# A change to a kernel

A Trainium2 kernel in Tile. Each change is traced through the code before it is run; then its result is given, and at the end why.

## The inputs

From the reference program:

~~~python
D_MODEL = 1024
BATCH = 1
SEQ = 256
DEPTH = 2
GRID_W = 64
CTX_LEN = 256
EPS = 1e-6
N_MOD = 6
N_BRANCH = 3
GLA_HEADS = 4
GLA_DK = 64
GLA_DV = 128
GLA_RANK = 16
GLA_TAU = 16.0
GLA_CHUNK = 64
GLA_SCALE = GLA_DK ** -0.5
FNET_GROUPS = 4
FNET_GROUP_W = 128
SWA_HEADS = 8
SWA_KV_HEADS = 2
SWA_HEAD_DIM = 64
SWA_GROUP = SWA_HEADS // SWA_KV_HEADS
WINDOW = 128
ROPE_BASE = 10000.0
AXIS_DIM = SWA_HEAD_DIM // 2
MOE_GROUPS = 4
MOE_EXPERTS_PER_GROUP = 4
MOE_EXPERTS = MOE_GROUPS * MOE_EXPERTS_PER_GROUP
MOE_TOPK = 2
D_EXPERT = 512
GLA_QK_W = GLA_HEADS * GLA_DK
GLA_V_W = GLA_HEADS * GLA_DV
FNET_W = FNET_GROUPS * FNET_GROUP_W
SWA_Q_W = SWA_HEADS * SWA_HEAD_DIM
SWA_KV_W = SWA_KV_HEADS * SWA_HEAD_DIM
IN_SIZES = [GLA_QK_W, GLA_V_W, SWA_KV_W, SWA_KV_W, GLA_QK_W, GLA_V_W, FNET_W, SWA_Q_W, N_BRANCH * D_MODEL]
IN_COLS = sum(IN_SIZES)
kernel_name = "hybrid_gla_fourier_swa_hmoe_dit"
_drawn_inputs = setup_inputs
def setup_inputs(seed: int = 0) -> dict:
    key = jax.random.key(seed)
    ks = jax.random.split(key, 24)
    D = D_MODEL
    def nrm(k, shape, s):
        return jax.random.normal(k, shape, jnp.float32) * s
    return {
        'x': nrm(ks[0], (BATCH, SEQ, D), 1.0),
        'c': nrm(ks[1], (BATCH, D), 1.0),
        'ctx': nrm(ks[2], (BATCH, CTX_LEN, D), 1.0),
        'c_ctx': nrm(ks[3], (D,), 1.0),
        'w_ada': nrm(ks[4], (DEPTH, D, N_MOD * D), 0.5 * D ** -0.5),
        'b_ada': nrm(ks[5], (DEPTH, N_MOD * D), 0.02),
        'g_mix': 1.0 + nrm(ks[6], (DEPTH, D), 0.05),
        'g_ffn': 1.0 + nrm(ks[7], (DEPTH, D), 0.05),
        'w_in': nrm(ks[8], (DEPTH, D, IN_COLS), D ** -0.5),
        'w_decay_down': nrm(ks[9], (DEPTH, 2, D, GLA_RANK), D ** -0.5),
        'w_decay_up': nrm(ks[10], (DEPTH, 2, GLA_RANK, GLA_QK_W), GLA_RANK ** -0.5),
        'b_decay': nrm(ks[11], (DEPTH, 2, GLA_QK_W), 0.5),
        'g_gla': 1.0 + nrm(ks[12], (DEPTH, GLA_DV), 0.05),
        'sink': nrm(ks[13], (DEPTH, SWA_HEADS), 0.5),
        'w_pa': nrm(ks[14], (DEPTH, GLA_V_W, D), GLA_V_W ** -0.5),
        'w_pb': nrm(ks[15], (DEPTH, FNET_W, D), FNET_W ** -0.5),
        'w_pc': nrm(ks[16], (DEPTH, SWA_Q_W, D), SWA_Q_W ** -0.5),
        'w_out': nrm(ks[17], (DEPTH, D, D), D ** -0.5),
        'w_router_group': nrm(ks[18], (DEPTH, D, MOE_GROUPS), D ** -0.5),
        'w_router_expert': nrm(ks[19], (DEPTH, D, MOE_EXPERTS), D ** -0.5),
        'w1': nrm(ks[20], (DEPTH, MOE_EXPERTS, D, D_EXPERT), D ** -0.5),
        'w3': nrm(ks[21], (DEPTH, MOE_EXPERTS, D, D_EXPERT), D ** -0.5),
        'w2': nrm(ks[22], (DEPTH, MOE_EXPERTS, D_EXPERT, D), D_EXPERT ** -0.5),
        'g_final': 1.0 + nrm(ks[23], (D,), 0.05),
    }
def setup_inputs(seed=0):
    import zlib
    import numpy as np
    out = dict(_drawn_inputs(seed))
    spreads = {}
    factors = {'g_gla': 5.601, 'sink': 37.416}
    for name, (base, spread) in spreads.items():
        noise = np.random.default_rng([zlib.crc32(name.encode()), seed]).standard_normal(out[name].shape)
        drawn = base * np.exp(spread * noise) if base else spread * noise
        out[name] = __import__('jax').numpy.asarray(drawn.astype(out[name].dtype))
    for name, factor in factors.items():
        out[name] = (out[name] * factor).astype(out[name].dtype)
    return out
~~~

## The kernel

This version passes the check below. Parts that the changes do not touch are left out, as marked.

~~~python
from contextlib import ExitStack
from itertools import chain
import numpy as np
import concourse.bass as bass
import concourse.tile as tile
from concourse import mybir
F32 = mybir.dt.float32
F32R = mybir.dt.float32r
BF = mybir.dt.bfloat16
I32 = mybir.dt.int32
U8 = mybir.dt.uint8
AF = mybir.ActivationFunctionType
OP = mybir.AluOpType
AX = mybir.AxisListType
PSUM = bass.MemoryType.PSUM
DRAM = bass.MemoryType.DRAM
P = 128
D = 1024
KD = 8
SEQ = 256
EPS = 1e-6
NE = 16
CAP = (128, 96)
RING = (6, 6)
ONCE = (0, 2)
AHEADG = 2
ROWS = ("0w123w", "w01w")
FE = 512
NCOL = 5888
C_KA, C_VA, C_KC, C_VC, C_QA, C_RA, C_UB, C_QC, C_G = 0, 256, 768, 896, 1024, 1280, 1792, 2304, 2816
LEVELS = [64, 32, 16, 8, 4, 2, 1, 0]
NEG = -1.0e30
BIGI = 4096.0
V_BADA, V_GMIX, V_GGLA, V_BDEC = 0, 16, 24, 25
# ... lines 35 to 84 left out
def ts(i, n):
    return slice(i * n, (i + 1) * n)
class Net:
    def __init__(self, tc, io, ctx, dbg):
        self.tc, self.io, self.ctx, self.dbg = tc, io, ctx, dbg
        self.nc = tc.nc
    def dump(self, name, ap):
        if name in self.dbg:
            self.nc.sync.dma_start(self.dbg[name], ap)
    def pool(self, stack, name, bufs=1, space=None, side=None):
        kw = {} if space is None else {"space": space}
        if space is not DRAM:
            kw["reuse_waits"] = "tile"
        if side is not None:
            kw["side"] = side
        return stack.enter_context(self.tc.tile_pool(name=name, bufs=bufs, **kw))
    def setup(self):
# ... lines 102 to 108 left out
        self.ident = kp.tile([P, P], F32, name="ident")
        nc.scalar.dma_start(self.ident, io["k_ident"])
        self.zero = kp.tile([P, P], F32, name="zero")
        nc.gpsimd.memset(self.zero, 0.0)
        self.nhalf = kp.tile([P, 16], F32, name="nhalf")
        nc.vector.memset(self.nhalf, -0.5)
        self.x = kp.tile([P, 4, D], F32, name="x")
        self.pri, self.hold, self.later, self.pre = None, [], [], None
        self.modd = [self.dr.tile([4, 2, D], F32, name=f"modd{l}") for l in range(2)]
    def setup_late(self):
        nc, io, kp = self.nc, self.io, self.kp
        def ld(name, key, shape, dt=F32):
            t = kp.tile(shape, dt, name=name)
            nc.sync.dma_start(t, io[key])
            return t
# ... lines 124 to 126 left out
        self.lmask = kp.tile([P, len(LEVELS) - 1, P], U8, name="lmask")
        self.iota = ld("iota", "k_iota", [P, P])
        self.small = ld("small", "k_small", [P, 32])
        self.sink = kp.tile([P, 2, 8], F32, name="sink")
        nc.sync.dma_start(self.sink, io["sink"].rearrange("l h -> (l h)").partition_broadcast(P)
                          .rearrange("p (l h) -> p l h", l=2))
        self.identb = kp.tile([P, P], BF, name="identb")
        nc.vector.tensor_copy(self.identb, self.ident)
        self.onesb = kp.tile([P, P], BF, name="onesb")
        nc.vector.memset(self.onesb, 1.0)
        self.trilb = kp.tile([P, P], BF, name="trilb")
        self.wmask = kp.tile([P, 2, SEQ], BF, name="wmask")
        self.iotab = kp.tile([P, P], BF, name="iotab")
# ... lines 140 to 142 left out
        tr = tp.tile([P, P], F32, name="tr")
        nc.sync.dma_start(tr, io["k_tril"])
        nc.vector.tensor_copy(self.trilb, tr)
        lm = tp.tile([P, len(LEVELS) - 1, P], F32, name="lm")
        nc.sync.dma_start(lm, io["k_lmask"])
        nc.vector.tensor_copy(self.lmask, lm)
        wm = tp.tile([P, 2, SEQ], F32, name="wm")
# ... lines 150 to 152 left out
    def psum(self, tag, bufs):
        return self.ps.tile([P, 512], F32, name=tag, tag=tag, bufs=bufs)
    def pA(self):
        return self.psum("pa", 2)
    def pF(self):
        return self.psum("pf", 1)
    def c1(self):
        return self.psum("c1", 2)
    def c2(self):
        return self.psum("c2", 2)
    def c3(self):
        return self.psum("c3", 1)
    def mm3s(self, out, ops):
        mm = self.nc.tensor.matmul
        for i, (lh, ll, rh, rl) in enumerate(ops):
            mm(out, lh, rh, start=(i == 0), stop=False)
            mm(out, lh, rl, start=False, stop=False)
        for i, (lh, ll, rh, rl) in enumerate(ops):
            mm(out, ll, rh, start=False, stop=(i == len(ops) - 1))
    def mm3(self, out, lh, ll, rh, rl, start, stop):
        mm = self.nc.tensor.matmul
        mm(out, lh, rh, start=start, stop=False)
        mm(out, lh, rl, start=False, stop=False)
        self.mm = mm(out, ll, rh, start=False, stop=stop)
    def wload(self, src, k, c, t=None):
        t = self.raw.tile([P, 2048], F32, name="wraw") if t is None else t
        v = t[:, :k * c].rearrange("p (k c) -> p k c", k=k)
        self.wd = self.nc.sync.dma_start(v, src.rearrange("(k p) c -> p k c", p=P))
        return v
    def held(self):
        so = ExitStack()
        for i in self.hold:
            so.enter_context(self.tc.issue_after(i.ins))
        return so
    def split(self, v, a, b, n=1):
        nc = self.nc
        so = self.held()
        h = self.hl.tile([P, 1024], F32R, name="whi")
        l = self.hl.tile([P, 1024], F32R, name="wlo")
# ... lines 192 to 199 left out
    def evict_hl(self, hi, lo, src):
        self.nc.scalar.activation(hi, src, AF.Copy)
        self.nc.vector.tensor_sub(lo, src, hi.bitcast(F32))
    def load_x(self):
        for t in range(4):
            src = self.io["x"] if t < 2 else self.io["ctx"]
            self.nc.sync.dma_start(self.x[:, t, :], src[0, ts(t % 2, P), :])
    def load_c(self):
# ... lines 208 to 210 left out
        cr = tp.tile([P, P], F32, name="v")
# ... lines 212 to 214 left out
        th = tp.tile([P, P], F32, name="th")
# ... lines 216 to 220 left out
        self.cT = kp.tile([P, KD, 32], F32, name="cT")
        nc.vector.memset(self.cT, 0.0)
        nc.vector.tensor_copy(self.cT[:, :, 0:2], ps[:, 0:16].rearrange("p (v k) -> p k v", v=2))
        self.sel = kp.tile([P, 2], F32, name="sel")
# ... lines 225 to 227 left out
        self.mod = [kp.tile([P, 16, 2], F32, name=f"mod{l}") for l in range(2)]
        self.gm = [kp.tile([P, KD, 2], F32, name=f"gm{l}") for l in range(2)]
    def load_vecs(self):
# ... lines 231 to 234 left out
        for l in range(2):
            v = tp.tile([P, P], F32, name="v")
            nc.vector.memset(v, 0.0)
            def row(r, ap, n):
                nc.scalar.dma_start(v[r:r + n, :], ap.rearrange("(a b) -> a b", b=P))
# ... lines 240 to 245 left out
            vt = kp.tile([P, 32], F32, name=f"vec{l}")
# ... lines 247 to 249 left out
    def ada(self, pool, l, chunks, bufs=2, alt=False):
        nc = self.nc
        w = self.io["w_ada"][l]
        for ch in chunks:
            ps = self.pA() if alt else self.pF()
            n = 4 if alt else 2
            for h in range(KD // n):
                v = pool.tile([P, n, 512], F32, name="adaw", bufs=bufs)
# ... lines 258 to 265 left out
            sb = pool.tile([P, 512], F32, name="adasb", bufs=2 if alt else 1)
# ... lines 267 to 277 left out
            br = pool.tile([2, 2, 512], F32, name="adab")
# ... lines 279 to 288 left out
    def mod_bcast(self, pool, l, kind, ns, name):
        return self.mod_rows(pool.tile([P, ns * D], F32, name=name), l, kind, ns)
    def mod_rows(self, t, l, kind, ns):
        t = t[:, :ns * D].rearrange("p (s d) -> p s d", s=ns)
        for s in range(ns):
            self.nc.sync.dma_start(t[:, s, :], self.modd[l][kind, s].partition_broadcast(P))
        return t
    def ada_gain(self, l):
        self.nc.vector.scalar_tensor_tensor(
            self.gm[l], self.mod[l][:, 8:16, :], 1.0,
            self.vec[l][:, V_GMIX:V_GMIX + 8][:, :, None].to_broadcast([P, KD, 2]),
            op0=OP.add, op1=OP.mult)
    def rsqrt_cols(self, tp, ss, n, scale, r=None):
        nc = self.nc
        r = tp.tile([P, n], F32, name="rsr", bufs=2) if r is None else r
        nc.vector.tensor_scalar(r, ss, scale, EPS, op0=OP.mult, op1=OP.add)
        self.pw = nc.gpsimd.tensor_tensor(r, r, self.nhalf[:, 0:n], op=OP.pow)
        return r
    def row_rstd(self, tp, t):
        nc = self.nc
        ss = tp.tile([P, 1], F32, name="ss", bufs=2)
        jk = tp.tile([P, D], BF, name="jk", bufs=2)
        self.sq = nc.scalar.activation(jk, self.x[:, t, :], AF.Square, accum_out=ss)
        return self.rsqrt_cols(tp, ss, 1, 1.0 / D)
    def behind(self, ins, first):
        self.tc.add_manual_dep(ins.ins, first.ins.name, mybir.DependencyInfo(
            mybir.DependencyClass.NoSync, mybir.DependencyReason.DATA), reason="issue order")
    def soon(self, t):
        if not self.pri:
            return ExitStack()
        return self.tc.high_priority(self.tc.cur_priority - self.pri[t])
    def norm_first(self):
# ... lines 321 to 324 left out
        hT = tp.tile([P, KD, 2 * SEQ], F32, name="hT")
        for s in range(2):
            xr = []
            for t in (2 * s, 2 * s + 1):
                r = self.row_rstd(tp, t)
                v = tp.tile([P, D], F32, name="xr", bufs=4)
# ... lines 331 to 366 left out
    def norm_in(self, l):
# ... lines 368 to 370 left out
        for s in range(2):
            xr = []
            for t in (2 * s, 2 * s + 1):
                with self.soon(t + 1):
                    r = self.row_rstd(tp, t)
                    v = tp.tile([P, D], F32, name="xr", bufs=4)
# ... lines 377 to 382 left out
            for k2 in range(4):
# ... lines 384 to 389 left out
                h = tp.tile([P, 2, SEQ], F32, name="hf", bufs=2)
# ... lines 391 to 399 left out
            if s == 0 and self.pri:
                for i, e in self.later:
                    self.behind(i, il if e else ih)
                self.hold.append(ih)
        st.close()
    def proj(self, whi, wlo, T, ps=None, kk=KD, rhi=None, rlo=None):
        ps = self.pA() if ps is None else ps
        rhi = self.hhi if rhi is None else rhi
        rlo = self.hlo if rlo is None else rlo
        self.mm3s(ps[:, :T], [(whi[:, k, :], wlo[:, k, :], rhi[:, k, :T], rlo[:, k, :T]) for k in range(kk)])
        return ps
    def tick(self, n):
        for _ in range(n):
            if next(self.filler, self) is self:
                break
    def win(self, l, c0, n, T, tick=0):
        src = self.io["w_in"][l]
        for i in range(0, n, 2):
            m = min(2, n - i)
            v, pre = self.pre if self.pre else (self.wload(src[:, c0 + i * P:c0 + (i + m) * P], KD, m * P), None)
            self.pre = None
            for j in range(m):
                wh, wl = pre if pre and j == 0 else self.split(v[:, :, ts(j, P)], KD, P)
                yield i + j, self.proj(wh, wl, T)
                self.tick(tick)
    def mixer(self, l, filler):
        nc, io = self.nc, self.io
        T = 2 * SEQ
# ... lines 428 to 432 left out
        self.yb = self.dr.tile([2 * TY, D], F32, name=f"yb{l}")
        def zero_rows():
            v = self.yb.rearrange("(a p) (b c) -> a p b c", p=P, c=P)
            for a in range(2 * nt):
                nc.sync.dma_start(v[a], self.zero[:, None, :].to_broadcast([P, KD, P]))
                yield
# ... lines 439 to 443 left out
        self.hhi = hp.tile([P, KD, T], F32R, name="hhi")
        self.hlo = hp.tile([P, KD, T], F32R, name="hlo")
# ... lines 446 to 464 left out
        wo = self.pool(so, "wo", side="right").tile([P, 2048], F32, name="wraw")
# ... lines 466 to 484 left out
        def half_cols(g):
            if g:
                next(g)
            for p in part:
                next(p, None)
            part[:] = [g]
        for c in range(4):
# ... lines 492 to 499 left out
            def mm_(t, i):
                for k in range(4):
                    self.mm3(ps[t // 2][:, ts(t % 2, 256)], mm[i][0][:, k, ts(t, P)], mm[i][1][:, k, ts(t, P)],
                             wp[i][0][:, k], wp[i][1][:, k], (i, k, t % 2) == (half[0], 0, 0),
                             (i, k, t % 2) == (half[1], 3, 1))
            def done(s):
                tm = op.tile([P, 2, 256], F32, name="tm", bufs=2)
                nc.vector.tensor_tensor(tm, ps[s].rearrange("p (t c) -> p t c", t=2),
                                        g1[:, s, ts(c, 256)][:, None, :].to_broadcast([P, 2, 256]), op=OP.mult)
                xs = self.x[:, 2 * s:2 * s + 2, ts(c, 256)]
                nc.vector.tensor_add(xs, xs, tm)
# ... lines 511 to 530 left out
    def open_y(self):
        self.sy, self.sm = ExitStack(), ExitStack()
        self.yp = self.pool(self.sy, "yp", bufs=2, side="right")
        self.m = self.pool(self.sm, "mp", side="right").tile([P, KD, self.TY], F32, name="m")
    def new_y(self):
        y = self.yp.tile([P, 2, 4, self.TY], F32R, name="y")
        return y[:, 0], y[:, 1]
    def merge(self, br, wp, yhi, ylo):
# ... lines 539 to 542 left out
        for j, ps in self.win(l, C_G + br * D, KD, TY, 3):
            t = sp.tile([P, 512], F32, name="gt")
# ... lines 545 to 556 left out
            else:
                u = sp.tile([P, 512], F32, name="gu")
# ... lines 559 to 567 left out
    def gla(self):
        st = ExitStack()
        nc, io, l, TY = self.nc, self.io, self.l, self.TY
        T = 2 * SEQ
        ns = TY // SEQ
        go = self.pool(st, "glao")
        ong = go.tile([P, ns * 2, 4, P], F32, name="ong")
        ssum = go.tile([P, ns * 2, 4], F32, name="ssum")
# ... lines 576 to 578 left out
        kT = gp.tile([P, 2, T], F32, name="kT")
        qT = gp.tile([P, 2, TY], F32, name="qT")
        def qproj():
            for j, ps in self.win(l, C_QA, 2, TY):
                nc.scalar.activation(qT[:, j, :], ps[:, :TY], AF.Copy, scale=0.125)
        def kproj():
            for j, ps in self.win(l, C_KA, 2, T):
                nc.scalar.activation(kT[:, j, :], ps, AF.Copy)
# ... lines 587 to 593 left out
        wdraw = dp.tile([P, KD, 2, 16], F32, name="wdraw")
        for d in range(2):
            nc.sync.dma_start(wdraw[:, :, d, :], io["w_decay_down"][l, d].rearrange("(k p) r -> p k r", p=P))
        wup = dp.tile([P, 2, 256], F32, name="wup")
# ... lines 598 to 600 left out
        wd = dp.tile([P, KD, P], F32, name="wd")
# ... lines 602 to 607 left out
        z1 = dp.tile([P, T], F32, name="z1")
        nc.scalar.activation(z1, ps, AF.Copy)
        zt, et = [], []
        for d in range(2):
            for hk in range(2):
                pz = self.c1()
                nc.tensor.matmul(pz, wup[:, d, ts(hk, P)], z1, start=True, stop=True)
                z = dp.tile([P, T], F32, name=f"z{d}{hk}")
                nc.scalar.activation(z, pz, AF.Identity,
                                     bias=self.vec[l][:, V_BDEC + 2 * d + hk:V_BDEC + 2 * d + hk + 1])
                e = dp.tile([P, T], F32, name=f"e{d}{hk}")
# ... lines 619 to 625 left out
        for d in range(2):
            for hk in range(2):
                i = 2 * d + hk
                nc.vector.scalar_tensor_tensor(zt[i], zt[i], 0.0, et[i], op0=OP.min, op1=OP.subtract)
                c = gp.tile([P, T], F32, name=f"cum{d}{hk}")
# ... lines 631 to 645 left out
        vt = gp.tile([P, 4, 512], F32, name="vt")
        S = {}
        for d in range(2):
            for hk in range(2):
                S[d, hk] = gp.tile([P, 256], F32, name=f"S{d}{hk}")
        se = ExitStack()
        gq = self.pool(se, "glav")
        for j, ps in self.win(l, C_VA, 4, T):
            vT = gq.tile([P, T], F32, name="vT", bufs=2)
# ... lines 655 to 659 left out
        for d in range(2):
            for hk in range(2):
                c = cum[d, hk]
                last = c[:, T - 1:T] if d == 0 else c[:, SEQ:SEQ + 1]
                kh = gq.tile([P, SEQ], F32, name="kh", bufs=2)
# ... lines 665 to 670 left out
                kht = gq.tile([P, 2, P], F32, name="kht", bufs=2)
# ... lines 672 to 682 left out
        for i in range(2):
            z = gs.tile([P, 2, TY], F32, name=f"Qz{i}")
# ... lines 685 to 688 left out
        def put_q(E, hk):
            nonlocal nq
            z = Qz[nq % 2]
            nq += 1
            for h in range(2):
                r = ts(h, 64)
                if E is None:
                    nc.gpsimd.tensor_scalar(z[r, h, :], qT[r, hk, :], 2.0, 0.0, op0=OP.mult, op1=OP.add)
                else:
                    nc.vector.tensor_mul(z[r, h, :E.shape[-1]], qT[r, hk, :E.shape[-1]], E[r])
            return z
        for hk in range(2):
            A = gs.tile([P, ns, 2, 2, SEQ], F32, name="A")
            cf, cb = cum[0, hk], cum[1, hk]
            for li, m in enumerate([128] + LEVELS):
                if m:
                    nb = TY // (2 * m)
                    DE = gs.tile([P, 2, TY], F32, name="DE", bufs=2)
# ... lines 707 to 719 left out
                    Kt = gs.tile([P, TY], F32, name="Kt", bufs=2)
# ... lines 721 to 746 left out
            for d in range(2):
                E = gs.tile([P, SEQ], F32, name="Ei", bufs=2)
                nc.scalar.activation(E, cum[d, hk][:, 0:SEQ], AF.Exp, scale=1.0 / 16)
                qs.append(put_q(E, hk))
            for t in range(2 * ns):
# ... lines 752 to 766 left out
                for h in range(2):
                    sq = gs.tile([P, P], F32, name="osq", bufs=2)
# ... lines 769 to 776 left out
        for h, ps in self.win(l, C_RA, 4, TY, 3):
            th = go.tile([P, TY], F32, name="rth")
            nc.scalar.activation(th, ps[:, :TY], AF.Tanh, scale=0.5)
            s_ = go.tile([P, TY], F32, name=f"sr{h}")
# ... lines 781 to 787 left out
        hg = gf.tile([P, 1], F32, name="hgg")
        nc.vector.tensor_scalar(hg, self.vec[l][:, V_GGLA:V_GGLA + 1], 0.5, None, op0=OP.mult)
        for h in range(4):
# ... lines 791 to 793 left out
            y = gf.tile([P, TY], F32, name="ya", bufs=2)
# ... lines 795 to 798 left out
    def swa(self, st):
        nc, io, l, TY = self.nc, self.io, self.l, self.TY
        T = 2 * SEQ
        sp = self.pool(st, "swa")
        cos, sin = self.cs[:, 0], self.cs[:, 1]
        qq = sp.tile([P, 4, TY], F32, name="qq")
        kz = [[sp.tile([P, T], F32, name=f"kz{g}{h}") for h in range(2)] for g in range(2)]
        vc = sp.tile([P, 4, P], F32, name="vc")
# ... lines 807 to 811 left out
        def rope(src, dst):
            pr = self.c1()
            nc.tensor.matmul(pr[:, :SEQ], self.rot, src[:, :SEQ], start=True, stop=True)
            a = tp.tile([P, SEQ], F32, name="ra", bufs=2)
            nc.gpsimd.tensor_mul(a, src[:, :SEQ], cos)
            b = tp.tile([P, SEQ], F32, name="rb", bufs=2)
            nc.vector.tensor_mul(b, pr[:, :SEQ], sin)
            nc.vector.tensor_add(dst, a, b)
# ... lines 820 to 822 left out
        kc = tp.tile([P, T], F32, name="kc")
# ... lines 824 to 833 left out
        vT = tp.tile([P, T], F32, name="vcT")
# ... lines 835 to 844 left out
        for i in range(4):
            g = i // 2
            for s in range(TY // SEQ):
                nk = 4 if s == 0 else 2
                pT = []
                for hh in range(2):
                    h = 2 * i + hh
                    kk = kz[g][hh]
                    PT = sp.tile([P, nk, SEQ], F32, name="PT", bufs=3, tag="PT")
                    for qt in range(2):
# ... lines 855 to 862 left out
                        mx = sp.tile([P, 4], F32, name="mx", bufs=3)
# ... lines 864 to 867 left out
                        pe = sp.tile([P, 512], F32, name="pe", bufs=3)
                        sm = sp.tile([P, 4], F32, name="sm", bufs=3)
# ... lines 870 to 888 left out
    def fourier(self, st):
# ... lines 890 to 894 left out
        d0 = tp.tile([P, 256], F32, name="d0")
        nc.sync.dma_start(d0, io["k_dch"])
        ch, cl = fp.tile([P, 256], F32R, name="chh"), fp.tile([P, 256], F32R, name="chl")
        self.evict_hl(ch, cl, d0)
        d1 = tp.tile([P, 2, 2, SEQ], F32, name="d1")
        nc.sync.dma_start(d1, io["k_dseq"])
        sh, sl = fp.tile([P, 2, 2, SEQ], F32R, name="sh"), fp.tile([P, 2, 2, SEQ], F32R, name="sl")
# ... lines 902 to 904 left out
        for g, ps in self.win(l, C_UB, 4, TY, 2):
            uh, ul = fp.tile([P, TY], F32R, name="uh", bufs=2), fp.tile([P, TY], F32R, name="ul", bufs=2)
            self.evict_hl(uh, ul, ps[:, :TY])
            Wh = fp.tile([P, nt, 2, P], F32R, name="Wh", bufs=2)
            Wl = fp.tile([P, nt, 2, P], F32R, name="Wl", bufs=2)
# ... lines 910 to 925 left out
    def router_w(self, pool, l):
        nc, io = self.nc, self.io
        ns = 2 - l
        wr = pool.tile([P, KD, 20], F32, name="wr")
        nc.sync.dma_start(wr[:, :, 0:4], io["w_router_group"][l].rearrange("(k p) g -> p k g", p=P))
        nc.sync.dma_start(wr[:, :, 4:20], io["w_router_expert"][l].rearrange("(k p) g -> p k g", p=P))
        gs = pool.tile([P, 2, 2, KD], F32, name="gs2")
# ... lines 933 to 935 left out
        self.wrg.append(self.kp.tile([P, ns, KD, 20], F32, name=f"wrg{l}"))
        self.bv.append(self.kp.tile([P, ns, 20], F32, name=f"bv{l}"))
        for s in range(ns):
# ... lines 939 to 941 left out
            for k in range(KD):
                sb = pool.tile([P, P], F32, name="sb")
# ... lines 944 to 948 left out
    def moe_pre(self, l, T, ww):
# ... lines 950 to 952 left out
        self.h2b = self.dr.tile([T, D], F32, name=f"h2b{l}")
        self.rings = [self.pool(self.sd, "ra", bufs=RING[l])] * RING[l] + [self.raw] * 2
        self.once = [self.pool(self.sd, "rc", bufs=ONCE[l])] * ONCE[l] if ONCE[l] else []
        if self.once:
            ww.append(self.wload(self.io["w_out"][l][:, ts(3, 256)], KD, 256, self.once[0].tile([P, 2048], F32, name="wraw")))
        self.hp = hp = self.pool(self.sh, "moeh", side="right")
        self.xtr = [hp.tile([P, 2, 2, P], F32, name=f"xtr{i}") for i in range(3)]
        self.g2 = self.mod_bcast(hp, l, 2, ns, "gm2")
        self.h2 = hp.tile([P, nt, D], F32, name="h2")
        self.s2 = self.mod_bcast(hp, l, 1, ns, "sh2")
        self.ssq = hp.tile([P, ns, 2, 4], F32, name="ssq")
        gen = self.pieces_of(l)
        self.pieces = chain([next(gen) for _ in range(RING[l])], gen)
    def ring(self):
        t = self.rings.pop(0)
        self.rings.append(t)
        return t.tile([P, 2048], F32, name="wraw")
    def pieces_of(self, l):
        def up(w, e, c):
            return self.wload(self.io[w][l, e, ts(c, 512), :], 4, 512, self.ring()), 2
        def down(e, c):
            return self.wload(self.io["w2"][l, e, ts(c, 256), :], 2, 1024, self.ring()), 1
        yield up("w1", 0, 0)
        for e in range(NE):
            yield up("w1", e, 1)
            yield up("w3", e, 0)
            yield up("w3", e, 1)
            if e + 1 < NE:
                yield up("w1", e + 1, 0)
            yield down(e, 0)
            yield down(e, 1)
    def splits_of(self):
        n = 5
        for v, a in self.pieces:
            for u in range(2):
                yield self.split(v[:, ts(u, a), :], a, 1024 // a, 4 if n > 3 else 1)
            n = max(1, n - 1)
    def moe_cols(self, c, s):
# ... lines 991 to 999 left out
        for t in range(2):
            jk = hp.tile([P, 256], BF, name="jk", bufs=2)
# ... lines 1002 to 1011 left out
    def moe_rows(self):
# ... lines 1013 to 1015 left out
        lg = self.lg = dp.tile([P, nt, 20], F32, name="lg")
        rr = hp.tile([P, ns, 2], F32, name="rr")
        lv = lg.rearrange("p (s t) c -> p s t c", s=ns)
        pv = self.pl[:, :nt * 20].rearrange("p (s t c) -> p s t c", s=ns, t=2)
        for s in range(ns):
            ss = hp.tile([P, 2], F32, name="ss", bufs=2)
            nc.vector.reduce_sum(ss, self.ssq[:, s], axis=AX.X)
            self.rsqrt_cols(hp, ss, 2, 1.0 / D, rr[:, s])
            for t in range(2):
                h, r = self.h2[:, 2 * s + t], rr[:, s, t:t + 1]
                with ExitStack() if s + t == 0 and ns == 2 else self.tc.issue_after(self.xe.ins):
                    nc.scalar.activation(h, h, AF.Copy, scale=r)
        nc.vector.tensor_tensor(lv, pv, rr[:, :, :, None].to_broadcast([P, ns, 2, 20]), op=OP.mult)
        nc.vector.tensor_tensor(lv, lv, self.bv[self.l][:, :, None, :].to_broadcast([P, ns, 2, 20]), op=OP.add)
        def shift(eng, t, c0, c1):
            h = self.h2[:, t, c0:c1]
            return eng.tensor_add(h, h, self.s2[:, t // 2, c0:c1])
        def rows(t):
            self.hw[t] = nc.sync.dma_start(self.h2b[ts(t, P), :], self.h2[:, t])
        self.hw = {}
        for t in range(nt):
            with ExitStack() if t == 0 and ns == 2 else self.tc.issue_after(self.pw.ins):
                shift(nc.gpsimd, t, 0, D if t < nt - 1 else D // 2)
            if t == nt - 1:
                self.rest = shift(nc.vector, t, D // 2, D)
            rows(t)
    def moe_ahead(self, l):
        n = 2 - l
        y1 = self.pool(self.sd, "rb1", bufs=n, side="right")
        y0 = self.pool(self.sd, "rb0", bufs=n, side="right")
        self.spare = y1
        self.rings[2:2] = self.once[1:] + [y0] * n + [y1] * (n - 1) + self.once[:1]
        gen = self.pieces
        first = [next(gen) for _ in range(len(self.rings) - ROWS[l].count("w"))]
        last = self.wd
        for o in ROWS[l]:
            if o == "w":
                with self.tc.issue_after(last.ins):
                    first.append(next(gen))
                last = self.wd
            else:
                self.behind(self.hw[int(o)], last)
                last = self.hw[int(o)]
        self.pieces = chain(first, gen)
        gen = self.splits_of()
        self.wsp = chain([next(gen) for _ in range(2)], gen)
    def moe(self, l):
        nc, io, tc = self.nc, self.io, self.tc
        T = 2 * SEQ if l == 0 else SEQ
        nt = T // P
        ns, cap = T // SEQ, CAP[l]
        dp, h2b, yb, lg = self.dp, self.h2b, self.yb, self.lg
        gund = self.dr.tile([NE, P, nt], F32, name=f"gund{l}")
        def tl(shape, name, dt=F32):
            return dp.tile(shape, dt, name=name)
        V = nc.vector
        w4 = self.small[:, 0:4][:, None, :].to_broadcast([P, nt, 4])
        w44 = self.small[:, 0:4][:, None, None, :].to_broadcast([P, nt, 4, 4])
        def first_max(src, w, sh, name):
            m = tl(sh, name + "m")
            V.reduce_max(m, src, axis=AX.X)
            eq = tl(sh + [4], name + "e")
            m_ = m[(slice(None),) * len(sh) + (None,)].to_broadcast(sh + [4])
            V.tensor_tensor(eq, src, m_, op=OP.is_ge)
            V.tensor_tensor(eq, eq, w, op=OP.mult)
            mw = tl(sh, name + "w")
            V.reduce_max(mw, eq, axis=AX.X)
            V.tensor_tensor(eq, eq, mw[(slice(None),) * len(sh) + (None,)].to_broadcast(sh + [4]), op=OP.is_equal)
            return m, eq
        self.dump(f"lg{l}", lg)
        le = lg[:, :, 4:20].rearrange("p t (g j) -> p t g j", g=4)
        m1, oh1 = first_max(le, w44, [P, nt, 4], "a")
        gmx, ohg = first_max(lg[:, :, 0:4], w4, [P, nt], "g")
        V.scalar_tensor_tensor(le, oh1, -3.0e38, le, op0=OP.mult, op1=OP.add)
        m2, oh2 = first_max(le, w44, [P, nt, 4], "b")
        O = tl([P, 2, nt, NE], "O")
        for r, oh in ((0, oh1), (1, oh2)):
            V.tensor_tensor(O[:, r].rearrange("p t (g j) -> p t g j", g=4), oh,
                            ohg[:, :, :, None].to_broadcast([P, nt, 4, 4]), op=OP.mult)
        Mf = tl([P, nt, NE], "Mf")
        V.tensor_add(Mf, O[:, 0], O[:, 1])
        Mb = tl([P, nt, NE], "Mb", BF)
        self.behind(self.rest, V.tensor_copy(Mb, Mf))
        pc = self.c2()
        for t in range(nt):
            for u in range(t + 1):
                nc.tensor.matmul(pc[:, ts(t, NE)], self.trilb if u == t else self.onesb, Mb[:, u, :],
                                 start=(u == 0), stop=(u == t))
        for u in range(nt):
            nc.tensor.matmul(pc[:, ts(nt, NE)], self.onesb, Mb[:, u, :], start=(u == 0), stop=(u == nt - 1))
        pm = tl([P, nt, NE], "pm")
        pcv = pc[:, :nt * NE].rearrange("p (t e) -> p t e", t=nt)
        V.scalar_tensor_tensor(pm, pcv, 1.0, Mf, op0=OP.add, op1=OP.mult)
        vals = tl([P, nt, NE, 3], "vals", BF)
        V.tensor_copy(vals[:, :, :, 2], O[:, 1])
        nc.gpsimd.tensor_copy(vals[:, :, :, 0], self.small[:, 4:5][:, :, None].to_broadcast([P, nt, NE]))
        for t in range(nt):
            nc.gpsimd.memset(vals[:, t, :, 1], float(t) - BIGI / P)
        sp = ExitStack()
        mp = self.pool(sp, "moem")
        sr = ExitStack()
        mr = self.pool(sr, "moea", side="right")
        pe = [mr.tile([P, nt, P], BF, name=f"pe{i}") for i in range(4)]
        xgs = []
        for i in range(AHEADG + 1):
            xg = mr.tile([P, D], F32, name=f"xg{i}")
            nc.gpsimd.memset(xg, 0.0)
            xgs.append(xg)
        tkf = tl([P, NE], "tkf")
        tki = tl([P, NE], "tki", I32)
        yki = tl([P, NE], "yki", I32)
        gsl = tl([P, NE], "gsl")
        gv = tl([P, nt, NE, 3], "gv", BF)
        def slots(a, b):
            n = b - a
            pv = self.pF()
            for i in range(n):
                for t in range(nt):
                    V.tensor_scalar(pe[i][:, t, :], self.iotab, pm[:, t, a + i:a + i + 1], None, op0=OP.is_equal)
                for t in range(nt):
                    nc.tensor.matmul(pv[:, ts(i, 3)], pe[i][:, t, :], vals[:, t, a + i, :],
                                     start=(t == 0), stop=(t == nt - 1))
            sv = mp.tile([P, 4, 3], F32, name="sv")
            sv = sv[:, :n]
            V.tensor_copy(sv, pv[:, :3 * n].rearrange("p (e c) -> p e c", c=3))
            tk = tkf[:, a:b]
            V.scalar_tensor_tensor(tk, sv[:, :, 1], float(P), sv[:, :, 0], op0=OP.mult, op1=OP.add)
            V.tensor_scalar(tki[:, a:b], tk, BIGI, None, op0=OP.add)
            V.tensor_scalar(tk, tk, BIGI, None, op0=OP.add)
            self.last = V.scalar_tensor_tensor(yki[:, a:b], sv[:, :, 2], float(T), tk, op0=OP.mult, op1=OP.add)
            return a, b
        def slot_gates(a, b):
            pv = self.pF()
            for i in range(b - a):
                for t in range(nt):
                    nc.tensor.matmul(pv[:, ts(i, 3)], pe[i][:, t, :], gv[:, t, a + i, :],
                                     start=(t == 0), stop=(t == nt - 1))
            V.reduce_sum(gsl[:, a:b], pv[:, :3 * (b - a)].rearrange("p (e c) -> p e c", c=3), axis=AX.X)
        def gather(e):
            return nc.gpsimd.indirect_dma_start(out=xgs[e % len(xgs)][:cap], out_offset=None, in_=h2b,
                                         in_offset=bass.IndirectOffsetOnAxis(ap=tki[:cap, e:e + 1], axis=0),
                                         bounds_check=T - 1, oob_is_err=False)
        def scatter(ye, e):
            return nc.gpsimd.indirect_dma_start(out=yb, out_offset=bass.IndirectOffsetOnAxis(ap=yki[:cap, e:e + 1], axis=0),
                                         in_=ye[:cap], in_offset=None, bounds_check=2 * T - 1, oob_is_err=False)
        first = slots(0, 1)
        gather(0)
        so = ExitStack()
        so.enter_context(tc.issue_after(self.last.ins))
        cnt = tl([P, 1], "cnt")
        V.reduce_max(cnt, pc[:, ts(nt, NE)], axis=AX.X)
        cnti = tl([P, 1], "cnti", I32)
        V.tensor_copy(cnti, cnt)
        gd = tl([P, nt, 4], "gd")
        V.tensor_tensor(gd, lg[:, :, 0:4], gmx[:, :, None].to_broadcast([P, nt, 4]), op=OP.subtract)
        nc.scalar.activation(gd, gd, AF.Exp)
        gg = tl([P, nt], "gg")
        V.reduce_sum(gg, gd, axis=AX.X)
        V.reciprocal(gg, gg)
        ed = tl([P, nt], "ed")
        V.tensor_sub(m2, m2, m1)
        V.tensor_tensor(m2, m2, ohg, op=OP.mult)
        V.reduce_sum(ed, m2, axis=AX.X)
        nc.scalar.activation(ed, ed, AF.Exp)
        G = tl([P, 2, nt], "G")
        p1 = tl([P, nt], "p1")
        V.tensor_scalar(p1, ed, 1.0, None, op0=OP.add)
        V.reciprocal(p1, p1)
        V.tensor_mul(G[:, 0], p1, gg)
        V.tensor_mul(G[:, 1], ed, G[:, 0])
        V.tensor_tensor(O, O, G[:, :, :, None].to_broadcast([P, 2, nt, NE]), op=OP.mult)
        Gt = tl([P, nt, NE], "Gt")
        V.tensor_add(Gt, O[:, 0], O[:, 1])
        gun = tl([P, NE, nt], "gun")
        V.scalar_tensor_tensor(gun.rearrange("p e t -> p t e"), pcv, float(CAP[l]), Gt, op0=OP.is_ge, op1=OP.mult)
        V.tensor_copy(gv[:, :, :, 0], Gt)
        V.tensor_sub(Gt, Gt, gv[:, :, :, 0])
        V.tensor_copy(gv[:, :, :, 1], Gt)
        V.tensor_sub(Gt, Gt, gv[:, :, :, 1])
        V.tensor_copy(gv[:, :, :, 2], Gt)
        wsp = [next(self.wsp) for _ in range(3)]
        self.wsp = chain(wsp, self.wsp)
        so.close()
        slot_gates(*first)
        slot_gates(*slots(1, 4))
        def tokens(e):
            xg = xgs[e % len(xgs)]
            xh = mp.tile([P, KD, P], F32R, name="xh", bufs=2)
            xl = mp.tile([P, KD, P], F32R, name="xl", bufs=2)
            for c in range(2):
                pt = self.c1()
                for k in range(4):
                    nc.tensor.transpose(pt[:, ts(k, P)], xg[:, ts(4 * c + k, P)], self.ident)
                self.evict_hl(xh[:, ts(c, 4)].rearrange("p a b -> p (a b)"),
                              xl[:, ts(c, 4)].rearrange("p a b -> p (a b)"), pt)
            return xh, xl
        def up(ps, xx, c):
            for u in range(2):
                wh, wl = next(self.wsp)
                for k in range(2):
                    kk = 4 * c + 2 * u + k
                    self.mm3(ps, xx[0][:, kk, :], xx[1][:, kk, :], wh[:, k, :], wl[:, k, :], kk == 0, kk == KD - 1)
        for e in range(1, AHEADG + 1):
            gather(e)
        xx = tokens(0)
        p1 = self.pA()
        up(p1, xx, 0)
        for e in range(NE):
            up(p1, xx, 1)
            xn = tokens(e + 1) if e + 1 < NE else None
            if e + 1 + AHEADG < NE:
                g = gather(e + 1 + AHEADG)
            if e:
                self.behind(scatter(*put), g)
            p3 = self.pA()
            for c in range(2):
                up(p3, xx, c)
            th = mp.tile([P, FE], F32, name="th", bufs=2)
            nc.scalar.activation(th, p1, AF.Tanh, scale=0.5)
            V.scalar_tensor_tensor(th, th, 1.0, p1, op0=OP.add, op1=OP.mult)
            V.tensor_mul(th, th, p3)
            pt = self.c3()
            for k in range(4):
                nc.tensor.transpose(pt[:, ts(k, P)], th[:, ts(k, P)], self.ident)
            hh = mp.tile([P, 4, P], F32R, name="hh", bufs=2)
            hl = mp.tile([P, 4, P], F32R, name="hl_", bufs=2)
            self.evict_hl(hh.rearrange("p a b -> p (a b)"), hl.rearrange("p a b -> p (a b)"), pt)
            xx = xn
            if e == NE - 2:
                sr.close()
                rp = self.pool(sr, "rows", side="right")
                gb = self.mod_bcast(rp, l, 3, ns, "gb")
            if e + 1 < NE:
                p1 = self.pA()
                up(p1, xx, 0)
            if e in (0, 3, 7):
                slot_gates(*slots((e + 1) // 4 * 4 + 4, (e + 1) // 4 * 4 + 8))
            p2 = [self.c2(), self.c2()]
            for k in range(4):
                wh, wl = next(self.wsp)
                for o in range(2):
                    self.mm3(p2[o], hh[:, k, :], hl[:, k, :], wh[:, 0, ts(o, 512)], wl[:, 0, ts(o, 512)],
                             k == 0, k == 3)
            ye = self.spare.tile([P, 2048], F32, name="wraw") if e == NE - 1 else mp.tile([P, D], F32, name="ye", bufs=3)
            for o in range(2):
                nc.scalar.activation(ye[:, ts(o, 512)], p2[o], AF.Copy, scale=gsl[:, e:e + 1])
            if e < NE - 1:
                put = (ye, e)
                continue
            oh = ye[:, D:D + T]
            for t in range(nt):
                V.tensor_scalar(oh[:, ts(t, P)], self.iota, float(P * t), tkf[:, e:e + 1],
                                op0=OP.add, op1=OP.is_equal)
        sp.close()
        def rows(t):
            yr = (self.ring() if t < 3 else rp.tile([P, 2048], F32, name="row3")).rearrange("p (r d) -> p r d", r=2)
            nc.sync.dma_start(yr, yb.rearrange("(r q) d -> q r d", r=2)[ts(t, P)])
            return yr
        yrs = [rows(t) for t in range(nt)]
        n = nc.values_load(cnti[0:1, 0:1], min_val=0, max_val=T)
        with tc.If(n > CAP[l]):
            self.moe_general(l, T, h2b, gun, gund, gb)
        self.pri = []
        for t in range(nt):
            self.pri.append(tc.cur_priority)
            yr = yrs[t]
            pt = [self.c1(), self.c2()]
            for o in range(2):
                nc.tensor.matmul(pt[o], oh[:, ts(t, P)], ye[:, ts(o, 512)], start=True, stop=True)
            i = [(nc.gpsimd.tensor_add(yr[:, 0], yr[:, 0], yr[:, 1]), False)]
            for o in range(2):
                i.append((V.tensor_add(yr[:, 1, ts(o, 512)], pt[o], yr[:, 0, ts(o, 512)]), True))
            self.later += i if t >= 2 else []
            V.tensor_mul(yr[:, 1], yr[:, 1], gb[:, t // 2])
            V.tensor_add(self.x[:, t], self.x[:, t], yr[:, 1])
        self.pri.append(tc.cur_priority)
        sr.close()
        self.sd.close()
        self.dump(f"x2{l}", self.x[:, :nt])
    def moe_general(self, l, T, h2b, gun, gund, g2):
        nc, io, tc = self.nc, self.io, self.tc
        nt = T // P
        nc.sync.dma_start(gund.rearrange("e p t -> p e t"), gun)
        for s in range(T // SEQ):
            with tc.tile_pool(name="gen", bufs=1) as gp:
                h2T = gp.tile([P, KD, SEQ], F32, name="gh2T")
                for t in range(2):
                    hr = gp.tile([P, D], F32, name="ghr")
                    nc.sync.dma_start(hr, h2b[ts(2 * s + t, P), :])
                    for k in range(KD):
                        pt = self.c1()
                        nc.tensor.transpose(pt[:, 0:P], hr[:, ts(k, P)], self.ident)
                        nc.vector.tensor_copy(h2T[:, k, ts(t, P)], pt[:, 0:P])
                with tc.For_i(0, NE, 1) as e:
                    gs = gp.tile([P, nt], F32, name="gs")
                    nc.sync.dma_start(gs, gund[bass.ds(e, 1)].rearrange("e p t -> p (e t)"))
                    hid = gp.tile([P, 4, SEQ], F32, name="hid")
                    for f in range(4):
                        ph = []
                        for w in ("w1", "w3"):
                            wt = gp.tile([P, KD, P], F32, name="wt")
                            nc.sync.dma_start(wt, io[w][l][bass.ds(e, 1), :, ts(f, P)]
                                              .rearrange("e (k p) c -> p (e k) c", p=P))
                            ps = self.pA()
                            for k in range(KD):
                                nc.tensor.matmul(ps[:, :SEQ], wt[:, k, :], h2T[:, k, :], start=(k == 0),
                                                 stop=(k == KD - 1))
                            ph.append(ps)
                        nc.scalar.activation(hid[:, f, :], ph[0][:, :SEQ], AF.Tanh, scale=0.5)
                        nc.vector.scalar_tensor_tensor(hid[:, f, :], hid[:, f, :], 1.0, ph[0][:, :SEQ],
                                                       op0=OP.add, op1=OP.mult)
                        nc.vector.tensor_mul(hid[:, f, :], hid[:, f, :], ph[1][:, :SEQ])
                    for c in range(4):
                        wt = gp.tile([P, 4, 256], F32, name="wt")
                        nc.sync.dma_start(wt, io["w2"][l][bass.ds(e, 1), :, ts(c, 256)]
                                          .rearrange("e (k p) c -> p (e k) c", p=P))
                        for t in range(2):
                            ps = self.pA()
                            for f in range(4):
                                nc.tensor.matmul(ps[:, :256], hid[:, f, ts(t, P)], wt[:, f, :],
                                                 start=(f == 0), stop=(f == 3))
                            yt = gp.tile([P, 256], F32, name="yt")
                            nc.vector.scalar_tensor_tensor(yt, ps[:, :256], gs[:, 2 * s + t:2 * s + t + 1],
                                                           g2[:, s, ts(c, 256)], op0=OP.mult, op1=OP.mult)
                            xs = self.x[:, 2 * s + t, ts(c, 256)]
                            nc.vector.tensor_add(xs, xs, yt)
    def finish(self, out):
        nc = self.nc
        st = ExitStack()
        tp = self.pool(st, "fin")
        gf = tp.tile([P, D], F32, name="gf")
        nc.sync.dma_start(gf, self.io["g_final"].partition_broadcast(P))
        for t in range(2):
            with self.soon(t + 1):
                r = self.row_rstd(tp, t)
                o = tp.tile([P, D], F32, name="o", bufs=2)
                nc.vector.scalar_tensor_tensor(o, self.x[:, t, :], r, gf, op0=OP.mult, op1=OP.mult)
                nc.sync.dma_start(out[0, ts(t, P), :], o)
        st.close()
def body(tc, io, out, dbg=None, upto=99):
    with ExitStack() as ctx:
        n = Net(tc, io, ctx, dbg or {})
        n.setup()
        n.load_c()
        def filler(pool):
            yield from n.ada(pool, 0, range(4, 12))
            yield from n.router_w(pool, 0)
            yield from n.ada(pool, 1, range(12))
            n.ada_gain(1)
            yield from n.router_w(pool, 1)
        n.mixer(0, filler)
        if upto < 2:
            return
        n.moe(0)
        if upto < 3:
            return
        n.mixer(1, None)
        if upto < 4:
            return
        n.moe(1)
        n.finish(out)
_INS = ["x", "c", "ctx", "c_ctx", "w_ada", "b_ada", "g_mix", "g_ffn", "w_in", "w_decay_down", "w_decay_up",
        "b_decay", "g_gla", "sink", "w_pa", "w_pb", "w_pc", "w_out", "w_router_group", "w_router_expert",
        "w1", "w3", "w2", "g_final"]
def kernel(**inputs):
    import concourse.bacc as bacc
    from concourse.bass_utils import run_bass_kernel_spmd
    nc = bacc.Bacc("TRN2", target_bir_lowering=False, num_devices=1)
    arrays, io = {}, {}
    host = {name: np.ascontiguousarray(inputs[name]) for name in _INS}
    host.update(consts())
    for name, a in host.items():
        key = f"in_{name}_dram"
        arrays[key] = a
        io[name] = nc.dram_tensor(key, a.shape, mybir.dt.from_np(a.dtype), kind="ExternalInput").ap()
    out = nc.dram_tensor("out_0_dram", (1, SEQ, D), F32, kind="ExternalOutput").ap()
    with tile.TileContext(nc) as tc:
        body(tc, io, out)
    r = run_bass_kernel_spmd(nc, [arrays], core_ids=[0])
    return r.results[0]["out_0_dram"]
~~~

## The check

Each version is built for the chip and then run in the instruction-level simulator with its race detector on. The run must end, and the outputs must be finite and agree with the reference within bounds. A version can fail by a data race, a semaphore race, a deadlock, NaN or inf, wrong values, a read of memory that it has not written, or a refusal by the build. The simulator fills memory that was never written with NaN and refuses most reads of bytes that still belong to an earlier tile. Tile gives a tile its slot at its first write; tiles of one tag take their slots in the order in which the code first writes them, while other ready work may be reordered; a deadlock over slots is found when the kernel is built. The race detector takes semaphore waits and drains, with what follows from them, as order. Queue order serves between TensorE's matmuls and transposes, except in the row-tile case below; on another engine it does not order a compute instruction's write after an earlier compute instruction's read, whatever the distance. It also counts as data races, when nothing orders them, two engines on one PSUM bank and 32-partition quadrant, reads included; two matmuls from different row tiles of one tiling mode into one bank and quadrant; and two Pool instructions in which different Q7 cores both read or both write the same 16 partitions, the cores being counted from each operand's start partition. A wait on an engine's compute instruction covers its earlier compute instructions. Most reads of SBUF or PSUM bytes last written under another tensor's name are refused, padding included.

## Change 1, to the kernel above

~~~diff
--- before.py
+++ after.py
@@ -1218,15 +1218,12 @@
         for e in range(1, AHEADG + 1):
             gather(e)
         xx = tokens(0)
+        gather(AHEADG + 1)
         p1 = self.pA()
         up(p1, xx, 0)
         for e in range(NE):
             up(p1, xx, 1)
             xn = tokens(e + 1) if e + 1 < NE else None
-            if e + 1 + AHEADG < NE:
-                g = gather(e + 1 + AHEADG)
-            if e:
-                self.behind(scatter(*put), g)
             p3 = self.pA()
             for c in range(2):
                 up(p3, xx, c)
@@ -1250,6 +1247,10 @@
                 up(p1, xx, 0)
             if e in (0, 3, 7):
                 slot_gates(*slots((e + 1) // 4 * 4 + 4, (e + 1) // 4 * 4 + 8))
+            if e + 2 + AHEADG < NE:
+                g = gather(e + 2 + AHEADG)
+            if e:
+                self.behind(scatter(*put), g)
             p2 = [self.c2(), self.c2()]
             for k in range(4):
                 wh, wl = next(self.wsp)
~~~

### Trace

1. Hunks, in order.
   - Hunk 1a adds `gather(AHEADG + 1)`, which is gather(3), after `xx = tokens(0)`. It touches `xgs[0]`, column 3 of `tki`, and DRAM `h2b`.
   - Hunk 1b removes gather(e+3) and the scatter of `put`, with its `behind` edge, from between `tokens(e + 1)` and `p3`.
   - Hunk 2 adds gather(e+4) under `e + 2 + AHEADG < NE`, and the same scatter, after the `slot_gates` line and before `p2`. It touches `xgs[(e+4)%3]`, `tki`, `yki`, the `ye` tag (3 slots) and `yb`. No shape, PSUM tag or pool changes.

2. Coverage of gathers. Gather 0 is issued after `first = slots(0, 1)`, gathers 1 and 2 by `for e in range(1, AHEADG + 1)`, and gather 3 by the new line. The loop issues 4 at e=0, 5 at e=1, 11 at e=7 and 15 at e=11, where 15 < 16. At e=12 the test is 16 < 16 and nothing is issued. Each of the 16 experts gets one gather.

3. Is a token buffer overwritten before it is read? `xgs` has AHEADG + 1 = 3 tiles. Gather(3) writes `xgs[0]`, and the transposes of `tokens(0)` that read it come just before in the code. In the loop, gather(e+4) writes `xgs[(e+1)%3]`, whose content was read by `xn = tokens(e + 1)` earlier in the same trip: e=0 gives `xgs[1]` after tokens(1), e=5 gives `xgs[0]` after tokens(6), and e=11 gives `xgs[0]` after tokens(12). These are named tiles with recorded accesses, so Tile puts the write-after-read wait on the DMA.

4. Does each `tokens` get the right expert? tokens(1) at e=0 reads `xgs[1]` from gather(1). tokens(3) at e=2 reads `xgs[0]`, last written by gather(3); gather(6), the next writer, follows in that trip. tokens(15) at e=14 reads `xgs[0]`, written by gather(15) at e=11. The old code also had a buffer's next writer follow its reader, so the contents agree.

5. Are the index columns written before use? `slots(1, 4)` writes `tki` columns 1 to 3 ahead of gather(3). At e=0 the range is 0//4·4... computed as (1)//4·4+4 = 4 to 8, so columns 4 to 7 are written just above gather(4). At e=3 the range is 8 to 12, and gather(7) needs column 7; gather(8) comes at e=4. At e=7 it is 12 to 16, and gather(12) comes at e=8. Every column precedes its gather in program order, which is what gives the read-after-write wait.

6. Is `g` bound when `self.behind(scatter(*put), g)` runs? The first use is at e=1, and e=0 has already bound gather(4). From e=12 on, `g` stays gather(15), issued at e=11, so the edge points backwards. `put` is (ye, e-1) from the end of the previous trip; the rebinding line comes after the new scatter.

7. Could the later scatter starve the `ye` slots? With `bufs=3`, ye(3) takes the slot of ye(0). scatter(0) is now coded at e=1, two trips before ye(3) is written. In general ye(e) needs scatter(e-3), coded in trip e-2. scatter(e-1) follows gather(e+4), which needs only tokens(e+1) and earlier slots; none of these needs ye(e+2). There is no cycle.

8. Closing of pools. `sr.close()` at e=14 frees `xgs` and `pe`. The last gather is coded at e=11 and the last transposes of `xgs` are tokens(15), coded above that close. The scatters moved past it read `ye` from `mp`, which `sp.close()` ends only after the loop. `rp` therefore inherits bytes whose users are all already recorded.

9. Does the combine still see all scatters? scatter(14) is issued at e=15, before `p2`. `rows(t)` reads `yb` after the loop and so gets a dependency on it. Expert 15 goes through `oh` and `ye` as before, and the scatter of 14 reads a `ye` of its own, not the spare tile.

10. Pool engine neighbours. The DMAs stay on the same queue with the same operands, and `:cap` rows (128 or 96) still lie inside the tiles. Rows beyond `cap` hold the `memset` zeros. Part of `split` is left out, but its order against a gather rests on recorded accesses.

11. Weighing: nothing found leads to a failure. The riskiest new access is gather(e+4) into `xgs[(e+1)%3]`; it is closed by `xn = tokens(e + 1)` standing above it in the same trip. The forecast is that the version passes.

Verdict before the run: it passes the check (chance of passing: 94 in 100).

### Result

The version passed the check.

## Why change 1 passed

A near version read memory that it had not written, or went out of bounds:

~~~text
RuntimeError: Attempt to read data for sbuf tensor tki_5388 (id: 761) accessed memory that's potentially conflicting with
  - adaw_4359 (line 257, 
~~~

From that version to this one:

~~~diff
--- before.py
+++ after.py
@@ -1225,8 +1225,4 @@
             up(p1, xx, 1)
             xn = tokens(e + 1) if e + 1 < NE else None
-            if e + 2 + AHEADG < NE:
-                g = gather(e + 2 + AHEADG)
-            if e:
-                self.behind(scatter(*put), g)
             p3 = self.pA()
             for c in range(2):
@@ -1252,4 +1248,8 @@
             if e in (0, 3, 7):
                 slot_gates(*slots((e + 1) // 4 * 4 + 4, (e + 1) // 4 * 4 + 8))
+            if e + 2 + AHEADG < NE:
+                g = gather(e + 2 + AHEADG)
+            if e:
+                self.behind(scatter(*put), g)
             p2 = [self.c2(), self.c2()]
             for k in range(4):
~~~

The place most easily broken is the index column behind each early gather. `gather(e)` reads `tki[:cap, e:e + 1]`, and `slots(a, b)` writes only `tki[:, a:b]`.

Before the loop, `slots(0, 1)` and `slots(1, 4)` fill columns 0 to 3, enough for gathers 0 to 3, the added `gather(AHEADG + 1)` included. At e=0 the loop issues gather(4). Columns 4 to 7 come from `slot_gates(*slots((e + 1) // 4 * 4 + 4, ...))` in that same trip. This version codes the gather below that line.

The near version coded it after `xn = tokens(e + 1)`, above the `slots` line, so gather(4) read column 4 with no writer before it. The message names `tki` and leftover bytes of `adaw`, which fits: the column still held an earlier tile's data. The message names no instruction; gather(4) is the likely reader, since gather(8) and gather(12) come one trip after their columns are written in either version.

The rule is the checker's: for most reads of SBUF or PSUM, the bytes must have been last written under that name before the read. Before the change, trip 0 issued gather(3), already covered by `slots(1, 4)`, and gather(4) waited for trip 1. Buffer reuse holds too, since `tokens(e + 1)` reads `xgs[(e+1)%3]` before gather(e+4) overwrites it.

On a chip. No chip run of this version is shown, and a pass in the simulator leaves that open.

The trace in hindsight. The forecast was right. Step 5 decided it: it counted columns 4 to 7 written at e=0 just above gather(4), then columns 8 to 11 at e=3 and 12 to 15 at e=7, each ahead of its gather. Step 10 leaned on the partly omitted `split`, without weight in the verdict. Step 11 ranked the `xgs` overwrite as riskiest, while the near run shows the index column breaking first. The pass settles, for the simulator, the doubts over `xgs` reuse and over `ye` slots with the later scatter.

To carry over. When an indirect gather is issued a trip earlier in a loop that fills its index table in batches, check at each batch boundary that the column it reads is written by a line above it, starting with the first trip.
